# A change to a kernel

A Trainium2 kernel in Tile for eight cores. Each change is traced through the code before it is run; then its result is given, and at the end why.

## The inputs

From the reference program:

~~~python
D_MODEL = 1024
BATCH = 1
SEQ = 256
DEPTH = 2
CHUNK = 64
N_EVEN = (DEPTH + 1) // 2
N_ODD = DEPTH // 2
CONV_DIM = D_MODEL // 2
SHORT_CONV_K = 3
HGRN_WIDTH = D_MODEL // 2
HGRN_HEAD_DIM = 128
HGRN_HEADS = HGRN_WIDTH // HGRN_HEAD_DIM
IN_SPLITS = [CONV_DIM, 2 * CONV_DIM, 3 * CONV_DIM,
             3 * CONV_DIM + HGRN_WIDTH, 3 * CONV_DIM + 2 * HGRN_WIDTH,
             3 * CONV_DIM + 3 * HGRN_WIDTH]
IN_PROJ_DIM = 3 * CONV_DIM + 4 * HGRN_WIDTH
CONF_K = 31
D_FF = 2816
N_EXPERTS = 8
TOP_K = 2
D_FF_EXPERT = 3584
EPS = 1e-6
kernel_name = "hybrid_shortconv_hgrn2_conformer_moe"
_drawn_inputs = setup_float32
def setup_float32(seed: int = 0) -> dict:
    key = jax.random.key(0)
    ks = jax.random.split(key, 32)
    D = D_MODEL
    nrm = lambda k, shape, fan_in: jax.random.normal(k, shape, jnp.float32) * (fan_in ** -0.5)
    gain = lambda k, shape: 1.0 + 0.02 * jax.random.normal(k, shape, jnp.float32)
    small = lambda k, shape: 0.01 * jax.random.normal(k, shape, jnp.float32)
    return {
        'x': jax.random.normal(ks[0], (BATCH, SEQ, D), jnp.float32),
        'ev_norm_mix': gain(ks[1], (N_EVEN, D)),
        'ev_w_in': nrm(ks[2], (N_EVEN, D, IN_PROJ_DIM), D),
        'ev_conv_w': nrm(ks[3], (N_EVEN, SHORT_CONV_K, CONV_DIM), SHORT_CONV_K),
        'hgrn_lower_bounds': 0.1 * jax.random.normal(ks[4], (DEPTH + 1, HGRN_WIDTH), jnp.float32),
        'ev_gnorm': gain(ks[5], (N_EVEN, HGRN_HEAD_DIM)),
        'ev_w_out': nrm(ks[6], (N_EVEN, D, D), D),
        'ev_norm_ffn': gain(ks[7], (N_EVEN, D)),
        'ev_ffn_w1': nrm(ks[8], (N_EVEN, D, D_FF), D),
        'ev_ffn_w3': nrm(ks[9], (N_EVEN, D, D_FF), D),
        'ev_ffn_w2': nrm(ks[10], (N_EVEN, D_FF, D), D_FF),
        'od_norm_mix': gain(ks[11], (N_ODD, D)),
        'od_w_pw1': nrm(ks[12], (N_ODD, D, 2 * D), D),
        'od_b_pw1': small(ks[13], (N_ODD, 2 * D)),
        'od_w_dw': nrm(ks[14], (N_ODD, CONF_K, D), CONF_K),
        'od_b_dw': small(ks[15], (N_ODD, D)),
        'od_ln_g': gain(ks[16], (N_ODD, D)),
        'od_ln_b': small(ks[17], (N_ODD, D)),
        'od_w_pw2': nrm(ks[18], (N_ODD, D, D), D),
        'od_b_pw2': small(ks[19], (N_ODD, D)),
        'od_norm_ffn': gain(ks[20], (N_ODD, D)),
        'od_router': nrm(ks[21], (N_ODD, D, N_EXPERTS), D),
        'od_moe_w1': nrm(ks[22], (N_ODD, N_EXPERTS, D, D_FF_EXPERT), D),
        'od_moe_w3': nrm(ks[23], (N_ODD, N_EXPERTS, D, D_FF_EXPERT), D),
        'od_moe_w2': nrm(ks[24], (N_ODD, N_EXPERTS, D_FF_EXPERT, D), D_FF_EXPERT),
        'final_norm': gain(ks[25], (D,)),
    }
def setup_float32(seed=0):
    import zlib
    import numpy as np
    out = dict(_drawn_inputs(seed))
    spreads = {}
    factors = {'ev_norm_ffn': 2.796,
     'od_b_pw1': 26.824,
     'od_b_dw': 3.247,
     'od_ln_b': 38.491,
     'od_b_pw2': 5.549,
     'od_norm_ffn': 2.941,
     'final_norm': 22.2,
     'od_ln_g': 2.863,
     'ev_gnorm': 2.939}
    for name, (base, spread) in spreads.items():
        noise = np.random.default_rng([zlib.crc32(name.encode()), seed]).standard_normal(out[name].shape)
        drawn = base * np.exp(spread * noise) if base else spread * noise
        out[name] = __import__('jax').numpy.asarray(drawn.astype(out[name].dtype))
    for name, factor in factors.items():
        out[name] = (out[name] * factor).astype(out[name].dtype)
    return out
def setup_inputs():
    return {k: jnp.asarray(v).astype(jnp.bfloat16) for k, v in setup_float32(0).items()}
~~~

## The kernel

This version passes the check below. Lines that stand in the diff are not repeated here, as marked.

~~~python
from concourse import mybir
import concourse.bass as bass
S8 = ("core_a", "core_b", "hbm")
F32 = mybir.dt.float32
F16 = mybir.dt.float16
BF16 = mybir.dt.bfloat16
I32 = mybir.dt.int32
AF = mybir.ActivationFunctionType
OP = mybir.AluOpType
EPS = 1e-6
def input_shard_spec():
    return {
        "ev_w_out": (None, None, S8),
        "ev_ffn_w1": (None, None, S8),
        "ev_ffn_w3": (None, None, S8),
        "ev_ffn_w2": (None, S8, None),
        "od_moe_w1": (None, S8, None, None),
        "od_moe_w3": (None, S8, None, None),
        "od_moe_w2": (None, S8, None, None),
    }
def kernel(tc, ins, outs):
    nc = tc.nc
    G = [list(range(8))]
    V, A, P, T, SP = nc.vector, nc.scalar, nc.gpsimd, nc.tensor, nc.sync
    pid = nc.partition_id()
    head = pid // 2
# ... lines 27 to 59 stand in the diff
            A.activation(out, tmp, AF.Exp, scale=-0.5)
        def sigm(out, z, tmp, scale=1.0, negbias=0.0):
# ... lines 62 to 126 stand in the diff
                for t in range(2):
# ... lines 128 to 134 stand in the diff
            for k in range(8):
                mm(p[:, 0:256], w[:, k, :], xg[:, k, :], k == 0, k == 7)
            return p
        pf = proj(wf, "pf")
        pss = bank("pss")
        for k in range(8):
            mm(pss[:, 0:256], ones[:], sq[:, k, :], k == 0, k == 7)
# ... lines 142 to 149 stand in the diff
        for t in range(2):
            for k in range(8):
# ... lines 152 to 185 stand in the diff
        Ac = et("Ac", (128, 3))
        V.tensor_tensor(out=Ac[:].unsqueeze(2), in0=bb4[:, 1:4, 31:32], in1=bb4[:, 0:3, 31:32], op=OP.subtract)
        A.activation(Ac[:], Ac[:], AF.Exp)
        E1 = et("E1")
        E2 = et("E2")
        D1f = D1[:].rearrange("p c l -> p (c l)")
        A.activation(E2[:], D1f, AF.Exp, scale=-1.0)
        A.activation(E1[:], D1f, AF.Exp)
        qn = et("qn")
        V.tensor_tensor(out=qn[:], in0=pq[:, 0:256], in1=Rb, op=OP.mult)
        kt = et("kt")
        V.tensor_tensor(out=kt[:], in0=kk_[:], in1=E2[:], op=OP.mult)
        qt = et("qt")
        V.tensor_tensor(out=qt[:], in0=qn[:], in1=E1[:], op=OP.mult)
        vs = et("vs", (128, 2, 128))
        vz = et("vz", (128, 2, 2, 128))
        V.memset(vz[:], 0.0)
        for t in range(2):
            V.tensor_scalar_mul(vs[:, t, :], pvv[:, t * 128:t * 128 + 128], R[:, 256 + t:257 + t])
            for h in range(2):
                V.tensor_copy(vz[64 * h:64 * h + 64, t, h, :], vs[64 * h:64 * h + 64, t, :])
        pkt = bank("pkt")
        for t in range(2):
            T.transpose(pkt[:, t * 128:t * 128 + 128], kt[:, t * 128:t * 128 + 128], identf[:])
        kT = et("kT", (128, 2, 128))
        A.activation(kT[:].rearrange("p t d -> p (t d)"), pkt[:, 0:256], AF.Copy)
        psc = bank("psc")
        for c in range(4):
            t, h = c // 2, c % 2
            mm(psc[64 * h:64 * h + 64, t * 64:t * 64 + 64], kt[:, 64 * c:64 * c + 64], qt[:, 64 * c:64 * c + 64], True, True)
        sm = et("sm", (128, 2, 128))
        V.memset(sm[:], 0.0)
        for h in range(2):
            V.copy_predicated(out=sm[64 * h:64 * h + 64, :, 64 * h:64 * h + 64], mask=mask[64 * h:64 * h + 64], data=psc[64 * h:64 * h + 64, 0:128].rearrange("p (a b) -> p a b", a=2))
        pu = bank("pu")
        mm(pu[:, 0:256], kT[:, 0, :], vz[:, 0].rearrange("p h e -> p (h e)"), True, True)
        mm(pu[:, 256:384], kT[:, 1, :], vz[:, 1, 0, :], True, True)
        Sp = et("Sp", (128, 3, 128))
        V.tensor_scalar_mul(Sp[:, 0, :], pu[:, 0:128], Ac[:, 0:1])
        SA = et("SA", (128, 2, 128))
        for c in (1, 2):
            V.tensor_scalar_mul(SA[:, c - 1, :], Sp[:, c - 1, :], Ac[:, c:c + 1])
            V.scalar_tensor_tensor(out=Sp[:, c, :], in0=pu[:, c * 128:c * 128 + 128], scalar=Ac[:, c:c + 1], in1=SA[:, c - 1, :], op0=OP.mult, op1=OP.add)
        po = bank("po")
        for t in range(2):
            mm(po[:, 128 * t:128 * t + 128], vs[:, t, :], sm[:, t, :], True, False, skip_group_check=True)
            for c in (2 * t, 2 * t + 1):
                if c:
                    mm(po[:, 64 * c:64 * c + 64], Sp[:, c - 1, :], qt[:, 64 * c:64 * c + 64], False, c == 2 * t + 1, skip_group_check=True)
        osq = et("osq", dt=BF16)
        A.activation(osq[:], po[:, 0:256], AF.Square)
        pso = bank("pso")
        mm(pso[:, 0:256], ones[:], osq[:], True, True)
        Ro = et("Ro")
        Rot = et("Rot")
        rstd(Ro[:], pso[:, 0:256], 128, Rot[:])
        yT = et("yT", dt=F16)
        zbg = et("zbg")
        V.tensor_tensor(out=zbg[:], in0=pbg[:, 0:256], in1=Rb, op=OP.mult)
        sgg = et("sgg")
# ... lines 246 to 252 stand in the diff
        R2 = et("R2")
        V.tensor_tensor(out=R2[0:64, :], in0=Rb[0:64, :], in1=Rb[0:64, :], op=OP.mult)
        ax2 = et("ax2")
        V.tensor_tensor(out=ax2[0:64, :], in0=pac[0:64, 0:256], in1=R2[0:64, :], op=OP.mult)
        cx = et("cx", (128, 258))
        V.memset(cx[0:64, 0:2], 0.0)
# ... lines 259 to 291 stand in the diff
        for r in range(8):
            mm(ph[:, 0:256], wo[:, r, :], Yg[:, r, :], False, r == 7, skip_group_check=True)
        h1s = et("h1s", dt=F16)
# ... lines 295 to 362 stand in the diff
        up = et("up", (128, 286), F16)
        V.memset(up[:, 0:30], 0.0)
        V.scalar_tensor_tensor(out=up[:, 30:286], in0=zc[:, 0, :], scalar=VT[:, 96:97], in1=sc_[:], op0=OP.add, op1=OP.mult)
        pcv = bank("pcv")
        for j in range(31):
# ... lines 368 to 391 stand in the diff
        Rl = et("Rl", (128, 32))
        Rlt = et("Rlt", (128, 32))
        rstd(Rl[:], pvr[:, 0:32], 1024, Rlt[:])
        zn = et("zn", (128, 8, 32))
        V.tensor_tensor(out=zn[:], in0=xc[:], in1=b32(VT[:, 24:32]), op=OP.mult)
# ... lines 397 to 424 stand in the diff
        lg = et("lg", (32, 8))
        V.tensor_copy(lg[:], pl[0:32, 0:8])
        m8 = et("m8", (32, 8))
        V.max(out=m8[:], in_=lg[:])
        le = et("le", (32, 8))
        V.tensor_scalar(out=le[:], in0=lg[:], scalar1=m8[:, 0:1], scalar2=None, op0=OP.subtract)
        A.activation(le[:], le[:], AF.Exp)
        gs = et("gs", (32, 8))
# ... lines 433 to 484 stand in the diff
        hf = et("hf", (128, 8, 32))
        V.tensor_tensor(out=hf[:].rearrange("p m t -> p (m t)"), in0=pfin[:, 0:256], in1=h3[:].rearrange("p m t -> p (m t)"), op=OP.add)
        sqf = et("sqf", (128, 8, 32), BF16)
        A.activation(sqf[:], hf[:], AF.Square)
        pfs = colsum(sqf, "pfs")
        Rn = et("Rn", (128, 32))
        Rnt = et("Rnt", (128, 32))
        rstd(Rn[:], pfs[:, 0:32], 1024, Rnt[:])
# ... lines 493 to 499 stand in the diff
                T.transpose(pT[0:32, m * 128:m * 128 + 128], of[:, 4 * j + m, :], identf[:])
            if j == 0:
# ... lines 502 to 508 stand in the diff
~~~

## The check

Each version is built for the chip and then run in the instruction-level simulator with its race detector on. The run must end, and the outputs must be finite and agree with the reference within bounds. A version can fail by a data race, a semaphore race, a deadlock, NaN or inf, wrong values, a read of memory that it has not written, or a refusal by the build. The simulator fills memory that was never written with NaN and refuses most reads of bytes that still belong to an earlier tile. Tile gives a tile its slot at its first write; tiles of one tag take their slots in the order in which the code first writes them, while other ready work may be reordered; a deadlock over slots is found when the kernel is built.

## Change 1, to the kernel above

~~~diff
--- before.py
+++ after.py
@@ -27,33 +27,64 @@
     def mm(out, lhsT, rhs, start, stop, **kw):
         T.matmul(out, lhsT=lhsT, rhs=rhs, start=start, stop=stop, **kw)
     with (
-        tc.sbuf_pool(name="cst", bufs=1) as cst,
-        tc.sbuf_pool(name="keep", bufs=1) as kp,
-        tc.sbuf_pool(name="work", bufs=2) as wk,
-        tc.sbuf_pool(name="wts", bufs=1) as wp,
+        tc.sbuf_pool(name="sb", bufs=1) as sb,
         tc.psum_pool(name="ps", bufs=8) as pp,
     ):
+        class Region:
+            def __init__(self, base, size):
+                self.base, self.size, self.cur = base, size, 0
+            def at(self, off, size):
+                return Region(self.base + off, size)
+            def __call__(self, shape, dt, name):
+                n = 1
+                for d in shape[1:]:
+                    n *= d
+                n = (n * mybir.dt.size(dt) + 31) // 32 * 32
+                assert self.cur + n <= self.size, (name, self.cur, n, self.size)
+                t = sb.tile(list(shape), dt, name=name, offset=self.base + self.cur)
+                self.cur += n
+                return t
+        rA = Region(0, 16 * 7168)
+        rB = Region(16 * 7168, 57344)
+        rH = Region(172032, 16384)
+        rK = Region(188416, 212800 - 188416)
+        KT = 7168
+        rS1 = rA.at(7 * KT, 9 * KT)
+        rF, rC = rA.at(14 * KT, KT), rA.at(15 * KT, KT)
+        q0, q1, q2, q3 = (rB.at(14336 * i, 14336) for i in range(4))
+        home = {}
+        for reg, names in (
+            (q0, "w13 wo xo"), (q1, "w2f pw1 Yg"), (q2, "dg Pf uT"), (q3, "H1 sqh Pr up cv Cg"),
+            (rF, "zz0 zz1 st ss pr"), (rC, "Rh Rht zc sc_ tc_"),
+            (rK, "wr wrb yT h1s h1o h2s H2 nbg iota ltri"),
+            (rH, "pw2"),
+        ):
+            for n in names.split():
+                home[n] = reg
+        cur = [rS1]
+        def AL(shape, dt, name):
+            return home.get(name, cur[0])(shape, dt, name)
         def bank(name, dt=F32):
             return pp.tile([128, 512 if dt == F32 else 1024], dt, tag="b", name=name)
         A.preload_act_table_set("natural_log_exp_and_others")
-        identf = cst.tile([128, 128], F32, name="identf")
+        identf = rK([128, 128], F32, "identf")
         P.memset(identf[:], 1.0)
         P.affine_select(out=identf[:], in_=identf[:], pattern=[[1, 128]], compare_op=OP.is_equal, fill=0.0, base=0, channel_multiplier=-1)
-        identb = cst.tile([128, 128], BF16, name="identb")
+        identb = rK([128, 128], BF16, "identb")
         V.tensor_copy(identb[:], identf[:])
-        ident16 = cst.tile([128, 128], F16, name="ident16")
+        ident16 = rK([128, 128], F16, "ident16")
         V.tensor_copy(ident16[:], identf[:])
-        ones = cst.tile([128, 128], BF16, name="ones")
+        ones = rK([128, 128], BF16, "ones")
         V.memset(ones[:], 1.0)
-        onesf = cst.tile([128, 256], F32, name="onesf")
+        onesf = AL([128, 256], F32, "onesf")
         V.memset(onesf[:], 1.0)
-        epst = cst.tile([128, 1], F32, name="epst")
+        epst = rK([128, 1], F32, "epst")
         V.memset(epst[:], EPS)
-        maskf = cst.tile([128, 2, 64], F32, name="maskf")
+        maskf = AL([128, 2, 64], F32, "maskf")
         P.memset(maskf[:], 1.0)
         for h in range(2):
             P.affine_select(out=maskf[64 * h:64 * h + 64], in_=maskf[64 * h:64 * h + 64], pattern=[[0, 2], [1, 64]], compare_op=OP.is_ge, fill=0.0, base=0, channel_multiplier=-1)
-        mask = cst.tile([128, 2, 64], I32, name="mask")
+        mask = AL([128, 2, 64], I32, "mask")
         V.tensor_copy(mask[:], maskf[:])
         def rstd(out, ss, n, tmp):
             A.activation(tmp, ss, AF.Ln, bias=epst[0:tmp.shape[0], :], scale=1.0 / n)
@@ -62,65 +93,82 @@
             A.activation(tmp, z, AF.Exp, scale=-scale, bias=negbias)
             A.activation(tmp, tmp, AF.Ln, bias=1.0)
             A.activation(out, tmp, AF.Exp, scale=-1.0)
-        def phase(name):
-            cm = tc.sbuf_pool(name=name, bufs=1, reuse_waits="tile")
-            return cm, cm.__enter__()
-        phc, ep = phase("ph1")
-        xt = ep.tile([128, 2, 1024], BF16, name="xt")
+        xt = AL([128, 2, 1024], BF16, "xt")
         for t in range(2):
             SP.dma_start(out=xt[:, t, :], in_=ins["x"][0, 128 * t:128 * t + 128, :])
-        Vr = cst.tile([128, 128], BF16, name="Vr")
+        Vr = rK([128, 128], BF16, "Vr")
         V.memset(Vr[:], 0.0)
-        for i, n in enumerate(["ev_norm_mix", "ev_norm_ffn", "od_norm_mix", "od_ln_g", "od_ln_b", "od_b_pw2", "od_norm_ffn"]):
-            A.dma_start(out=Vr[8 * i:8 * i + 8, :], in_=ins[n][0].rearrange("(k p) -> k p", p=128))
-        A.dma_start(out=Vr[56:64, :], in_=ins["final_norm"][:].rearrange("(k p) -> k p", p=128))
-        A.dma_start(out=Vr[64:95, :], in_=ins["od_w_dw"][0, :, bass.ds(pid * 128, 128)])
-        A.dma_start(out=Vr[95:96, :], in_=ins["od_b_dw"][:, bass.ds(pid * 128, 128)])
-        A.dma_start(out=Vr[96:97, :], in_=ins["od_b_pw1"][:, bass.ds(pid * 128, 128)])
-        A.dma_start(out=Vr[97:98, :], in_=ins["od_b_pw1"][:, bass.ds(pid * 128 + 1024, 128)])
+        A.dma_start(out=Vr[0:8, :], in_=ins["ev_norm_mix"][0].rearrange("(k p) -> k p", p=128))
         A.dma_start(out=Vr[98:101, :], in_=ins["hgrn_lower_bounds"][:, bass.ds(head * 128, 128)])
         A.dma_start(out=Vr[101:102, 64:128], in_=ins["ev_gnorm"][:, bass.ds((pid % 2) * 64, 64)])
         A.dma_start(out=Vr[102:105, 0:64], in_=ins["ev_conv_w"][0, :, bass.ds(pid * 64, 64)])
+        Vq = rK([128, 128], BF16, "Vq")
+        V.memset(Vq[:], 0.0)
         win = ins["ev_w_in"][0]
         def wload(t, off, n):
             SP.dma_start(out=t, in_=win[:, bass.ds(off, n)].rearrange("(k p) n -> p k n", p=128))
-        wf = ep.tile([128, 8, 128], BF16, name="wf")
+        wf = AL([128, 8, 128], BF16, "wf")
         wload(wf[:], head * 128 + 2048, 128)
-        wq = ep.tile([128, 8, 128], BF16, name="wq")
+        wq = AL([128, 8, 128], BF16, "wq")
         wload(wq[:], head * 128 + 1536, 128)
-        wi = ep.tile([128, 8, 128], BF16, name="wi")
+        wi = AL([128, 8, 128], BF16, "wi")
         wload(wi[:, :, 0:64], pid * 64 + 2624 - (pid % 2) * 128, 64)
         wload(wi[:, :, 64:128], pid * 64 + 2560, 64)
-        wac = ep.tile([128, 8, 128], BF16, name="wac")
+        wac = AL([128, 8, 128], BF16, "wac")
         wload(wac[:, :, 0:64], pid * 64, 64)
         wload(wac[:, :, 64:128], pid * 64 + 1024, 64)
-        wbg = ep.tile([128, 8, 128], BF16, name="wbg")
+        wbg = AL([128, 8, 128], BF16, "wbg")
         wload(wbg[:, :, 0:64], pid * 64 + 512, 64)
         wload(wbg[:, :, 64:128], pid * 64 + 3072, 64)
-        xo = wp.tile([128, 2, 128], BF16, name="xo")
-        SP.dma_start(out=xo[:], in_=ins["x"][0, :, bass.ds(pid * 128, 128)].rearrange("(t p) n -> p t n", p=128))
-        wo = wp.tile([128, 8, 128], BF16, name="wo")
+        for i, n in enumerate(["ev_norm_ffn", "od_norm_mix", "od_ln_g", "od_ln_b", "od_b_pw2", "od_norm_ffn"]):
+            SP.dma_start(out=Vq[8 * i + 8:8 * i + 16, :], in_=ins[n][0].rearrange("(k p) -> k p", p=128))
+        SP.dma_start(out=Vq[56:64, :], in_=ins["final_norm"][:].rearrange("(k p) -> k p", p=128))
+        SP.dma_start(out=Vq[64:95, :], in_=ins["od_w_dw"][0, :, bass.ds(pid * 128, 128)])
+        SP.dma_start(out=Vq[95:96, :], in_=ins["od_b_dw"][:, bass.ds(pid * 128, 128)])
+        SP.dma_start(out=Vq[96:97, :], in_=ins["od_b_pw1"][:, bass.ds(pid * 128, 128)])
+        SP.dma_start(out=Vq[97:98, :], in_=ins["od_b_pw1"][:, bass.ds(pid * 128 + 1024, 128)])
+        bulk = []
+        def bload(out, in_):
+            d = SP.dma_start(out=out, in_=in_)
+            if len(bulk) >= 3:
+                tc.add_manual_dep(d.ins, bulk[-3].ins.name, mybir.DependencyInfo(mybir.DependencyClass.Sync, mybir.DependencyReason.DATA), reason="bulk window")
+            bulk.append(d)
+        xo = AL([128, 2, 128], BF16, "xo")
+        bload(xo[:], ins["x"][0, :, bass.ds(pid * 128, 128)].rearrange("(t p) n -> p t n", p=128))
+        wo = AL([128, 8, 128], BF16, "wo")
         for h in range(2):
-            SP.dma_start(out=wo[64 * h:64 * h + 64], in_=ins["ev_w_out"][0, 512 * h:512 * h + 512, :].rearrange("(r p) n -> p r n", p=64))
-        w13 = wp.tile([128, 8, 2, 352], BF16, name="w13")
+            bload(wo[64 * h:64 * h + 64], ins["ev_w_out"][0, 512 * h:512 * h + 512, :].rearrange("(r p) n -> p r n", p=64))
+        w13 = AL([128, 8, 2, 352], BF16, "w13")
         for j, n in enumerate(["ev_ffn_w1", "ev_ffn_w3"]):
-            SP.dma_start(out=w13[:, :, j, :], in_=ins[n][0].rearrange("(k p) n -> p k n", p=128))
-        w2f = wp.tile([128, 3, 1024], BF16, name="w2f")
-        SP.dma_start(out=w2f[:, 0:2, :], in_=ins["ev_ffn_w2"][0, 0:256, :].rearrange("(k p) n -> p k n", p=128))
-        SP.dma_start(out=w2f[0:96, 2, :], in_=ins["ev_ffn_w2"][0, 256:352, :])
-        pw1 = wp.tile([128, 8, 2, 128], BF16, name="pw1")
+            bload(w13[:, :, j, :], ins[n][0].rearrange("(k p) n -> p k n", p=128))
+        w2f = AL([128, 3, 1024], BF16, "w2f")
+        bload(w2f[:, 0:2, :], ins["ev_ffn_w2"][0, 0:256, :].rearrange("(k p) n -> p k n", p=128))
+        bload(w2f[0:96, 2, :], ins["ev_ffn_w2"][0, 256:352, :])
+        pw1 = AL([128, 8, 2, 128], BF16, "pw1")
         for j in range(2):
-            SP.dma_start(out=pw1[:, :, j, :], in_=ins["od_w_pw1"][0, :, bass.ds(pid * 128 + 1024 * j, 128)].rearrange("(k p) n -> p k n", p=128))
-        pw2 = wp.tile([128, 8, 1024], BF16, name="pw2")
-        SP.dma_start(out=pw2[:], in_=ins["od_w_pw2"][0].rearrange("(k p) n -> p k n", p=128))
-        wrb = wp.tile([128, 8, 8], BF16, name="wrb")
-        SP.dma_start(out=wrb[:], in_=ins["od_router"][0].rearrange("(k p) n -> p k n", p=128))
+            bload(pw1[:, :, j, :], ins["od_w_pw1"][0, :, bass.ds(pid * 128 + 1024 * j, 128)].rearrange("(k p) n -> p k n", p=128))
+        wrb = AL([128, 8, 8], BF16, "wrb")
+        bload(wrb[:], ins["od_router"][0].rearrange("(k p) n -> p k n", p=128))
+        W1 = [None] * 8
+        W3 = [None] * 8
+        def wtile(k, which):
+            (W1 if which == 0 else W3)[k] = t = rA.at((8 * which + k) * KT, KT)([128, 3584], BF16, f"wm{which}{k}")
+            src = ins["od_moe_w3" if which else "od_moe_w1"][0, 0]
+            for h in range(2):
+                bload(t[:, 1792 * h:1792 * h + 1792], src[128 * k:128 * k + 128, 1792 * h:1792 * h + 1792])
+        for k in range(4):
+            wtile(k, 0)
+        pw2 = AL([128, 8, 1024], BF16, "pw2")
+        for h in range(4):
+            bload(pw2[:, 2 * h:2 * h + 2, :], ins["od_w_pw2"][0, 256 * h:256 * h + 256, :].rearrange("(k p) n -> p k n", p=128))
+        for k in range(4, 7):
+            wtile(k, 0)
         pv = bank("pv", BF16)
         T.transpose(pv[:, 0:128], Vr[:], identb[:])
-        VT = cst.tile([128, 128], F32, name="VT")
-        V.tensor_copy(VT[:], pv[:, 0:128])
-        xg = ep.tile([128, 8, 256], F16, name="xg")
-        sq = ep.tile([128, 8, 256], BF16, name="sq")
+        VS = rK([128, 128], F32, "VS")
+        V.tensor_copy(VS[:], pv[:, 0:128])
+        xg = AL([128, 8, 256], F16, "xg")
+        sq = AL([128, 8, 256], BF16, "sq")
         for kb in range(2):
             pt = bank("pt", BF16)
             for kk in range(4):
@@ -128,7 +176,7 @@
                     T.transpose(pt[:, kk * 256 + t * 128:kk * 256 + t * 128 + 128], xt[:, t, (kb * 4 + kk) * 128:(kb * 4 + kk) * 128 + 128], identb[:])
             for kk in range(4):
                 k = kb * 4 + kk
-                V.tensor_scalar_mul(xg[:, k, :], pt[:, kk * 256:kk * 256 + 256], VT[:, k:k + 1])
+                V.tensor_scalar_mul(xg[:, k, :], pt[:, kk * 256:kk * 256 + 256], VS[:, k:k + 1])
             A.activation(sq[:, kb * 4:kb * 4 + 4, :].rearrange("p k t -> p (k t)"), pt[:], AF.Square)
         def proj(w, name):
             p = bank(name)
@@ -142,8 +190,8 @@
         for t in range(2):
             for k in range(8):
                 mm(pss[:, 256 + t:257 + t], sq[:, k, t * 128:t * 128 + 128], ones[:, 0:1], k == 0, k == 7)
-        R = ep.tile([128, 258], F32, name="R")
-        Rtmp = ep.tile([128, 258], F32, name="Rtmp")
+        R = AL([128, 258], F32, "R")
+        Rtmp = AL([128, 258], F32, "Rtmp")
         rstd(R[:], pss[:, 0:258], 1024, Rtmp[:])
         pq = proj(wq, "pq")
         pvv = bank("pvv")
@@ -152,34 +200,34 @@
                 mm(pvv[:, t * 128:t * 128 + 128], xg[:, k, t * 128:t * 128 + 128], wi[:, k, :], k == 0, k == 7)
         pac = proj(wac, "pac")
         pbg = proj(wbg, "pbg")
-        lbm = cst.tile([128, 1], F32, name="lbm")
-        V.tensor_tensor(out=lbm[:], in0=VT[:, 98:99], in1=VT[:, 99:100], op=OP.max)
-        V.tensor_tensor(out=lbm[:], in0=lbm[:], in1=VT[:, 100:101], op=OP.max)
-        lbe = cst.tile([128, 3], F32, name="lbe")
-        V.tensor_scalar(out=lbe[:], in0=VT[:, 98:101], scalar1=lbm[:], scalar2=None, op0=OP.subtract)
-        lbs = cst.tile([128, 1], F32, name="lbs")
+        lbm = rK([128, 1], F32, "lbm")
+        V.tensor_tensor(out=lbm[:], in0=VS[:, 98:99], in1=VS[:, 99:100], op=OP.max)
+        V.tensor_tensor(out=lbm[:], in0=lbm[:], in1=VS[:, 100:101], op=OP.max)
+        lbe = rK([128, 3], F32, "lbe")
+        V.tensor_scalar(out=lbe[:], in0=VS[:, 98:101], scalar1=lbm[:], scalar2=None, op0=OP.subtract)
+        lbs = rK([128, 1], F32, "lbs")
         A.activation(lbe[:], lbe[:], AF.Exp, accum_out=lbs[:])
         V.reciprocal(lbs[:], lbs[:])
-        lb = cst.tile([128, 1], F32, name="lb")
+        lb = rK([128, 1], F32, "lb")
         V.tensor_tensor(out=lb[:], in0=lbe[:, 0:1], in1=lbs[:], op=OP.mult)
-        oml = cst.tile([128, 1], F32, name="oml")
+        oml = rK([128, 1], F32, "oml")
         V.tensor_scalar(out=oml[:], in0=lb[:], scalar1=-1.0, scalar2=1.0, op0=OP.mult, op1=OP.add)
+        noml = rK([128, 1], F32, "noml")
+        V.tensor_scalar(out=noml[:], in0=lb[:], scalar1=1.0, scalar2=None, op0=OP.subtract)
         def et(name, shape=(128, 256), dt=F32):
-            return ep.tile(list(shape), dt, name=name)
+            return AL(shape, dt, name)
         Rb = R[:, 0:256]
         zf = et("zf")
         V.tensor_tensor(out=zf[:], in0=pf[:, 0:256], in1=Rb, op=OP.mult)
         tf = et("tf")
         sg = et("sg")
         sigm(sg[:], zf[:], tf[:])
-        fg = et("fg")
-        V.tensor_scalar(out=fg[:], in0=sg[:], scalar1=oml[:], scalar2=lb[:], op0=OP.mult, op1=OP.add)
         lf = et("lf")
-        A.activation(lf[:], fg[:], AF.Ln)
+        A.activation(lf[:], sg[:], AF.Ln, scale=oml[:], bias=lb[:])
         bb = et("bb")
         V.tensor_tensor_scan(bb[:], onesf[:], lf[:], 0.0, op0=OP.mult, op1=OP.add)
         kk_ = et("kk_")
-        V.tensor_scalar(out=kk_[:], in0=fg[:], scalar1=-1.0, scalar2=1.0, op0=OP.mult, op1=OP.add)
+        V.tensor_scalar(out=kk_[:], in0=sg[:], scalar1=noml[:], scalar2=oml[:], op0=OP.mult, op1=OP.add)
         bb4 = bb[:].rearrange("p (c l) -> p c l", l=64)
         D1 = et("D1", (128, 4, 64))
         V.tensor_tensor(out=D1[:], in0=bb4, in1=bb4[:, :, 31:32].broadcast_to([128, 4, 64]), op=OP.subtract)
@@ -246,7 +294,7 @@
         gt_ = et("gt_")
         sigm(sgg[64:128, :], zbg[64:128, :], gt_[64:128, :])
         wg = et("wg")
-        V.scalar_tensor_tensor(out=wg[64:128, :], in0=zbg[64:128, :], scalar=VT[64:128, 101:102], in1=sgg[64:128, :], op0=OP.mult, op1=OP.mult)
+        V.scalar_tensor_tensor(out=wg[64:128, :], in0=zbg[64:128, :], scalar=VS[64:128, 101:102], in1=sgg[64:128, :], op0=OP.mult, op1=OP.mult)
         orn = et("orn")
         V.tensor_tensor(out=orn[64:128, :], in0=po[64:128, 0:256], in1=Ro[64:128, :], op=OP.mult)
         V.tensor_tensor(out=yT[64:128, :], in0=orn[64:128, :], in1=wg[64:128, :], op=OP.mult)
@@ -259,33 +307,42 @@
         V.tensor_tensor(out=cx[0:64, 2:258], in0=ax2[0:64, :], in1=pac[64:128, 0:256], op=OP.mult)
         cva = et("cva")
         cvb = et("cvb")
-        V.tensor_scalar_mul(cva[0:64, :], cx[0:64, 2:258], VT[0:64, 104:105])
-        V.scalar_tensor_tensor(out=cvb[0:64, :], in0=cx[0:64, 1:257], scalar=VT[0:64, 103:104], in1=cva[0:64, :], op0=OP.mult, op1=OP.add)
-        V.scalar_tensor_tensor(out=cva[0:64, :], in0=cx[0:64, 0:256], scalar=VT[0:64, 102:103], in1=cvb[0:64, :], op0=OP.mult, op1=OP.add)
-        V.tensor_tensor(out=yT[0:64, :], in0=cva[0:64, :], in1=zbg[0:64, :], op=OP.mult)
-        def allgather(dst, src, pat="R p f -> S p R f"):
+        V.tensor_scalar_mul(cva[0:64, :], cx[0:64, 2:258], VS[0:64, 104:105])
+        V.scalar_tensor_tensor(out=cvb[0:64, :], in0=cx[0:64, 1:257], scalar=VS[0:64, 103:104], in1=cva[0:64, :], op0=OP.mult, op1=OP.add)
+        V.scalar_tensor_tensor(out=cva[0:64, :], in0=cx[0:64, 0:256], scalar=VS[0:64, 102:103], in1=cvb[0:64, :], op0=OP.mult, op1=OP.add)
+        last_y = V.tensor_tensor(out=yT[0:64, :], in0=cva[0:64, :], in1=zbg[0:64, :], op=OP.mult)
+        pv2 = bank("pv2", BF16)
+        T.transpose(pv2[:, 0:128], Vq[:], identb[:])
+        VT = rK([128, 128], F32, "VT")
+        A.activation(VT[:], pv2[:, 0:128], AF.Copy)
+        nbg = rK([128, 1], F32, "nbg")
+        P.tensor_scalar_mul(nbg[:], VT[:, 97:98], -1.0)
+        dg = AL([128, 31, 128], BF16, "dg")
+        for j in range(31):
+            P.tensor_scalar_mul(dg[:, j, :], identb[:], VT[:, 64 + j:65 + j])
+        for k in range(8):
+            P.tensor_scalar_mul(pw1[:, k].rearrange("p j n -> p (j n)").bitcast(F16), pw1[:, k].rearrange("p j n -> p (j n)"), VT[:, 16 + k:17 + k])
+        iota = AL([128, 256], F16, "iota")
+        P.iota(iota[:], pattern=[[1, 256]], base=0, channel_multiplier=0, allow_small_or_imprecise_dtypes=True)
+        ltri = AL([128, 128], BF16, "ltri")
+        P.memset(ltri[:], 1.0)
+        P.affine_select(out=ltri[:], in_=ltri[:], pattern=[[1, 128]], compare_op=OP.is_gt, fill=0.0, base=0, channel_multiplier=-1)
+        def allgather(dst, src, pat="R p f -> S p R f", sizes=None):
             with tc.collective(replica_groups=G, shared_outs=[dst], sems=1) as cc:
-                inc = cc.remote_dma_broadcast_einops(dst, src, remote_sem=cc.sems[0], repeat=pat)
+                inc = cc.remote_dma_broadcast_einops(dst, src, remote_sem=cc.sems[0], repeat=pat, sizes=sizes)
                 cc.wait_inc(cc.sems[0], inc, acquire=[dst])
         def alltoall(dst, src):
             with tc.collective(replica_groups=G, shared_outs=[dst], sems=1) as cc:
                 inc = cc.remote_dma_broadcast_einops(dst, src, remote_sem=cc.sems[0], rearrange="R p S c -> S p R c")
                 cc.wait_inc(cc.sems[0], inc, acquire=[dst])
-        for k in range(8):
-            V.tensor_scalar_mul(w13[:, k].rearrange("p j n -> p (j n)").bitcast(F16), w13[:, k].rearrange("p j n -> p (j n)"), VT[:, 8 + k:9 + k])
-        for k in range(8):
-            V.tensor_scalar_mul(pw1[:, k].rearrange("p j n -> p (j n)").bitcast(F16), pw1[:, k].rearrange("p j n -> p (j n)"), VT[:, 16 + k:17 + k])
-        dg = wp.tile([128, 31, 128], BF16, name="dg")
-        for j in range(31):
-            V.tensor_scalar_mul(dg[:, j, :], identb[:], VT[:, 64 + j:65 + j])
-        wr = wp.tile([128, 8, 8], F32, name="wr")
-        V.tensor_copy(wr[:], wrb[:])
-        yTk = kp.tile([128, 256], F16, name="yTk")
-        V.tensor_copy(yTk[:], yT[:])
-        phc.__exit__(None, None, None)
-        phc, ep = phase("ph2")
-        Yg = ep.tile([128, 8, 256], F16, name="Yg")
-        allgather(Yg[:], yTk[:])
+        cur[0] = None
+        Yg = AL([128, 8, 256], F16, "Yg")
+        allgather(Yg[:], yT[:])
+        with tc.issue_after(last_y.ins):
+            for k in range(8):
+                V.tensor_scalar_mul(w13[:, k].rearrange("p j n -> p (j n)").bitcast(F16), w13[:, k].rearrange("p j n -> p (j n)"), VT[:, 8 + k:9 + k])
+            wr = AL([128, 8, 8], F32, "wr")
+            V.tensor_copy(wr[:], wrb[:])
         ph = bank("ph")
         for t in range(2):
             mm(ph[:, t * 128:t * 128 + 128], xo[:, t, :], identb[:], t == 0, False, skip_group_check=True)
@@ -295,68 +352,67 @@
         V.tensor_copy(h1s[:], ph[:, 0:256])
         h1o = et("h1o")
         A.activation(h1o[:], ph[:, 0:256], AF.Copy)
-        def stats(H, name):
-            s = ep.tile([128, 8, 256], BF16, name="sqh" + name)
-            A.activation(s[:, 0:4, :], H[:, 0:4, :], AF.Square)
-            V.tensor_tensor(out=s[:, 4:8, :], in0=H[:, 4:8, :], in1=H[:, 4:8, :], op=OP.mult)
-            p = bank("pst" + name)
+        for k in range(7, 8):
+            wtile(k, 0)
+        for k in range(0, 6):
+            wtile(k, 1)
+        sqh = AL([128, 8, 256], BF16, "sqh")
+        Rh, Rht = et("Rh"), et("Rht")
+        def stats(H):
+            A.activation(sqh[:, 0:4, :], H[:, 0:4, :], AF.Square)
+            V.tensor_tensor(out=sqh[:, 4:8, :], in0=H[:, 4:8, :], in1=H[:, 4:8, :], op=OP.mult)
+            p = bank("pst")
             for k in range(8):
-                mm(p[:, 0:256], ones[:], s[:, k, :], k == 0, k == 7)
-            r = et("Rh" + name)
-            rt = et("Rht" + name)
-            rstd(r[:], p[:, 0:256], 1024, rt[:])
-            return r
-        H1 = ep.tile([128, 8, 256], F16, name="H1")
+                mm(p[:, 0:256], ones[:], sqh[:, k, :], k == 0, k == 7)
+            rstd(Rh[:], p[:, 0:256], 1024, Rht[:])
+        H1 = AL([128, 8, 256], F16, "H1")
         allgather(H1[:], h1s[:])
-        uT = ep.tile([128, 3, 256], F16, name="uT")
-        Rf = None
+        uT = AL([128, 3, 256], F16, "uT")
         MT = [(0, 128), (128, 128), (256, 96)]
-        pzs = []
+        zzs = [AL([128, 2, 256], F32, f"zz{i}") for i in range(2)]
+        st, ss, pr = et("st"), et("ss"), et("pr")
         for mi, (m0, ms) in enumerate(MT):
             pz = bank("pz")
             for j in range(2):
                 for k in range(8):
                     mm(pz[0:ms, j * 256:j * 256 + 256], w13[:, k, j, m0:m0 + ms].bitcast(F16), H1[:, k, :], k == 0, k == 7)
-            if Rf is None:
-                Rf = stats(H1, "f")
-            zz = wk.tile([128, 2, 256], F32, name="zz")
-            V.tensor_tensor(out=zz[0:ms], in0=pz[0:ms, :].rearrange("p (j t) -> p j t", j=2), in1=Rf[0:ms, :].unsqueeze(1).broadcast_to([ms, 2, 256]), op=OP.mult)
-            st = wk.tile([128, 256], F32, name="st")
-            ss = wk.tile([128, 256], F32, name="ss")
+            if mi == 0:
+                stats(H1)
+            zz = zzs[mi % 2]
+            V.tensor_tensor(out=zz[0:ms], in0=pz[0:ms, :].rearrange("p (j t) -> p j t", j=2), in1=Rh[0:ms, :].unsqueeze(1).broadcast_to([ms, 2, 256]), op=OP.mult)
             sigm(ss[0:ms, :], zz[0:ms, 0, :], st[0:ms, :])
-            pr = wk.tile([128, 256], F32, name="pr")
             V.tensor_tensor(out=pr[0:ms, :], in0=zz[0:ms, 0, :], in1=zz[0:ms, 1, :], op=OP.mult)
             V.tensor_tensor(out=uT[0:ms, mi, :], in0=pr[0:ms, :], in1=ss[0:ms, :], op=OP.mult)
-        Pf = ep.tile([128, 8, 256], F16, name="Pf")
+        wtile(6, 1)
+        Pf = AL([128, 8, 256], F16, "Pf")
         for j in range(4):
             pp2 = bank("pp2")
-            for d in range(2):
-                D = 2 * j + d
+            for dd in range(2):
+                D = 2 * j + dd
                 for mi, (m0, ms) in enumerate(MT):
-                    mm(pp2[:, d * 256:d * 256 + 256], w2f[0:ms, mi, D * 128:D * 128 + 128], uT[0:ms, mi, :], mi == 0, mi == 2)
+                    mm(pp2[:, dd * 256:dd * 256 + 256], w2f[0:ms, mi, D * 128:D * 128 + 128], uT[0:ms, mi, :], mi == 0, mi == 2)
             o_ = Pf[:, 2 * j:2 * j + 2, :].rearrange("p d t -> p (d t)")
             if j % 2 == 0:
                 V.tensor_copy(o_, pp2[:])
             else:
                 A.activation(o_, pp2[:], AF.Copy)
-        Pr = ep.tile([128, 8, 256], F16, name="Pr")
+        Pr = AL([128, 8, 256], F16, "Pr")
         alltoall(Pr[:], Pf[:])
         ph2 = bank("ph2")
         for r in range(8):
             mm(ph2[:, 0:256], ident16[:], Pr[:, r, :], r == 0, r == 7)
         h2s = et("h2s", dt=F16)
         V.tensor_tensor(out=h2s[:], in0=ph2[:, 0:256], in1=h1o[:], op=OP.add)
-        H2 = ep.tile([128, 8, 256], F16, name="H2")
+        H2off = rK.cur
+        H2 = AL([128, 8, 256], F16, "H2")
         allgather(H2[:], h2s[:])
         pz = bank("pzc")
         for j in range(2):
             for k in range(8):
                 mm(pz[:, j * 256:j * 256 + 256], pw1[:, k, j, :].bitcast(F16), H2[:, k, :], k == 0, k == 7)
-        Rc = stats(H2, "c")
+        stats(H2)
         zc = et("zc", (128, 2, 256))
-        V.tensor_tensor(out=zc[:], in0=pz[:].rearrange("p (j t) -> p j t", j=2), in1=Rc[:].unsqueeze(1).broadcast_to([128, 2, 256]), op=OP.mult)
-        nbg = cst.tile([128, 1], F32, name="nbg")
-        V.tensor_scalar_mul(nbg[:], VT[:, 97:98], -1.0)
+        V.tensor_tensor(out=zc[:], in0=pz[:].rearrange("p (j t) -> p j t", j=2), in1=Rh[:].unsqueeze(1).broadcast_to([128, 2, 256]), op=OP.mult)
         sc_ = et("sc_")
         tc_ = et("tc_")
         sigm(sc_[:], zc[:, 1, :], tc_[:], negbias=nbg[:])
@@ -368,24 +424,43 @@
             mm(pcv[:, 0:256], dg[:, j, :], up[:, j:j + 256], j == 0, j == 30)
         cv = et("cv", dt=F16)
         V.tensor_scalar(out=cv[:], in0=pcv[:, 0:256], scalar1=VT[:, 95:96], scalar2=None, op0=OP.add)
-        Cg = ep.tile([128, 8, 32], F16, name="Cg")
+        Cg = AL([128, 8, 32], F16, "Cg")
         alltoall(Cg[:], cv[:].rearrange("p (s c) -> p s c", s=8))
-        h2b = kp.tile([128, 8, 32], F32, name="h2b") if True else et("h2b", (128, 8, 32))
+        wtile(7, 1)
+        W2 = [None] * 28
+        w2src = ins["od_moe_w2"][0, 0]
+        def w2quarter(i):
+            t = rB.at(14336 * i, 14336)([128, 7, 1024], BF16, f"wm2{i}")
+            for a, n in ((0, 2), (2, 2), (4, 2), (6, 1)):
+                f = 7 * i + a
+                bload(t[:, a:a + n, :], w2src[128 * f:128 * f + 128 * n, :].rearrange("(k p) n -> p k n", p=128))
+            for a in range(7):
+                W2[7 * i + a] = t[:, a, :]
+        for i in range(3):
+            w2quarter(i)
+        h2b = rK([128, 8, 32], F32, "h2b")
         V.tensor_tensor(out=h2b[:], in0=H2[:, :, bass.ds(pid * 32, 32)], in1=VT[:, 40:48].unsqueeze(2).broadcast_to([128, 8, 32]), op=OP.add)
-        def colsum(src, name, w=None):
+        h3 = rK([128, 8, 32], F32, "h3")
+        Xs = rK([32, 1032], BF16, "Xs")
+        Xtoff = rK.cur
+        Xt = rK([128, 2, 1032], BF16, "Xt")
+        cur[0] = rK.at(rK.cur, rK.size - rK.cur)
+        def colsum(src, name):
             p = bank(name)
             for k in range(8):
-                mm(p[:, 0:32], ones[:] if w is None else w, src[:, k, :], k == 0, k == 7)
+                mm(p[:, 0:32], ones[:], src[:, k, :], k == 0, k == 7)
             return p
         def b8(ap):
             return ap.unsqueeze(1).broadcast_to([128, 8, 32])
         def b32(ap):
             return ap.unsqueeze(2).broadcast_to([128, 8, 32])
         pmu = colsum(Cg, "pmu")
+        Tmp0 = rK.cur + cur[0].cur
         mu = et("mu", (128, 32))
         V.tensor_scalar_mul(mu[:], pmu[:, 0:32], 1.0 / 1024)
         xc = et("xc", (128, 8, 32))
         V.tensor_tensor(out=xc[:], in0=Cg[:], in1=b8(mu[:]), op=OP.subtract)
+        w2quarter(3)
         sqc = et("sqc", (128, 8, 32), BF16)
         A.activation(sqc[:], xc[:], AF.Square)
         pvr = colsum(sqc, "pvr")
@@ -397,28 +472,28 @@
         V.tensor_tensor(out=zn[:], in0=zn[:], in1=b8(Rl[:]), op=OP.mult)
         V.tensor_tensor(out=zn[:], in0=zn[:], in1=b32(VT[:, 32:40]), op=OP.add)
         sl = et("sl", (128, 8, 32))
-        slt = et("slt", (128, 8, 32))
-        sigm(sl[:], zn[:], slt[:])
+        sigm(sl[:], zn[:], xc[:])
         zl = et("zl", (128, 8, 32), F16)
         V.tensor_tensor(out=zl[:], in0=zn[:], in1=sl[:], op=OP.mult)
         pp3 = bank("pp3")
         for m in range(8):
             for r in range(8):
                 mm(pp3[:, m * 32:m * 32 + 32], pw2[:, r, m * 128:m * 128 + 128], zl[:, r, :], r == 0, r == 7)
-        h3 = kp.tile([128, 8, 32], F32, name="h3")
         V.tensor_tensor(out=h3[:].rearrange("p m t -> p (m t)"), in0=pp3[:, 0:256], in1=h2b[:].rearrange("p m t -> p (m t)"), op=OP.add)
-        sq3 = et("sq3", (128, 8, 32), BF16)
-        A.activation(sq3[:], h3[:], AF.Square)
-        p3 = colsum(sq3, "p3")
-        R3 = et("R3", (128, 32))
-        R3t = et("R3t", (128, 32))
-        rstd(R3[:], p3[:, 0:32], 1024, R3t[:])
-        hg = et("hg", (128, 8, 32))
+        A.activation(sqc[:], h3[:], AF.Square)
+        p3 = colsum(sqc, "p3")
+        rstd(Rl[:], p3[:, 0:32], 1024, Rlt[:])
+        hg, hn = xc, sl
         V.tensor_tensor(out=hg[:], in0=h3[:], in1=b32(VT[:, 48:56]), op=OP.mult)
-        hn = et("hn", (128, 8, 32))
-        V.tensor_tensor(out=hn[:], in0=hg[:], in1=b8(R3[:]), op=OP.mult)
-        hs = et("hs", (128, 8, 32), BF16)
-        V.tensor_copy(hs[:], hn[:])
+        V.tensor_tensor(out=hn[:], in0=hg[:], in1=b8(Rl[:]), op=OP.mult)
+        for j in range(2):
+            pT = bank("pTx")
+            for m in range(4):
+                T.transpose(pT[0:32, m * 128:m * 128 + 128], hn[:, 4 * j + m, :], identf[:])
+            if j == 0:
+                V.tensor_copy(Xs[:, 0:512], pT[0:32, :])
+            else:
+                A.activation(Xs[:, 512:1024], pT[0:32, :], AF.Copy)
         pl = bank("pl")
         for k in range(8):
             mm(pl[0:32, 0:8], hn[:, k, :], wr[:, k, :], k == 0, k == 7)
@@ -433,52 +508,102 @@
         gsum = et("gsum", (32, 1))
         V.scalar_tensor_tensor(out=gs[:], in0=lg[:], scalar=m8[:, 1:2], in1=le[:], op0=OP.is_ge, op1=OP.mult, accum_out=gsum[:])
         V.reciprocal(gsum[:], gsum[:])
-        V.tensor_scalar_mul(gs[:], gs[:], gsum[:])
-        gd = et("gd", (32, 8, 32), F16)
-        V.tensor_tensor(out=gd[:], in0=identf[0:32, 0:32].unsqueeze(1).broadcast_to([32, 8, 32]), in1=gs[:].unsqueeze(2).broadcast_to([32, 8, 32]), op=OP.mult)
-        pg = bank("pg")
-        mm(pg[:, 0:256], ones[0:32, :], gd[:].rearrange("p e t -> p (e t)"), True, True)
-        gb = et("gb", (128, 8, 32), F16)
-        V.tensor_copy(gb[:].rearrange("p e t -> p (e t)"), pg[:, 0:256])
-        X = kp.tile([128, 8, 8, 32], BF16, name="X")
-        GB = kp.tile([128, 8, 32], F16, name="GB")
-        allgather(X[:].rearrange("p r k t -> p r (k t)"), hs[:].rearrange("p k t -> p (k t)"))
-        alltoall(GB[:], gb[:])
+        V.tensor_scalar_mul(Xs[:, 1024:1032].bitcast(F16), gs[:], gsum[:])
+        allgather(Xt[:], Xs[:], "R (p t) c -> S (R p) t c", sizes={"p": 16, "t": 2})
         A.preload_act_table_set("silu_and_others")
-        phc.__exit__(None, None, None)
-        w1 = ins["od_moe_w1"][0, 0]
-        w3 = ins["od_moe_w3"][0, 0]
-        w2 = ins["od_moe_w2"][0, 0]
-        with tc.sbuf_pool(name="moe", bufs=1) as mp:
-            hT = mp.tile([128, 28, 256], BF16, name="hT")
+        gate = et("gate", (128, 2))
+        V.tensor_copy(gate[:].unsqueeze(2), Xt[:, :, 1024:1032].bitcast(F16)[:, :, bass.ds(pid, 1)])
+        sel = et("sel", (128, 2))
+        V.tensor_scalar(out=sel[:], in0=gate[:], scalar1=0.0, scalar2=None, op0=OP.is_gt)
+        s2 = et("s2", (128, 1), BF16)
+        V.tensor_tensor(out=s2[:], in0=sel[:, 0:1], in1=sel[:, 1:2], op=OP.add)
+        pn = bank("pn")
+        mm(pn[:, 0:1], ltri[:], s2[:], True, True)
+        mm(pn[0:1, 2:3], ones[:, 0:1], s2[:], True, True)
+        cnt = et("cnt", (1, 1), I32)
+        V.tensor_scalar(out=cnt[:], in0=pn[0:1, 2:3], scalar1=1.0, scalar2=None, op0=OP.max)
+        reg = T.value_load(cnt[0:1, 0:1], min_val=1, max_val=256)
+        msh = T.move_shape([T.shape_register(0)], [[(1, reg)]])
+        pos = et("pos", (128, 2))
+        V.tensor_scalar(out=pos[:, 0:1], in0=pn[:, 0:1], scalar1=1.0, scalar2=None, op0=OP.add)
+        V.tensor_tensor(out=pos[:, 1:2], in0=pos[:, 0:1], in1=sel[:, 0:1], op=OP.add)
+        V.tensor_tensor(out=pos[:], in0=pos[:], in1=sel[:], op=OP.mult)
+        V.tensor_scalar(out=pos[:], in0=pos[:], scalar1=1.0, scalar2=None, op0=OP.subtract)
+        cur[0] = rK.at(Tmp0, 5120)
+        Pm = AL([128, 2, 256], BF16, "Pm")
+        Pg = AL([128, 2, 256], BF16, "Pg")
+        for t in range(2):
+            V.tensor_scalar(out=Pm[:, t, :], in0=iota[:], scalar1=pos[:, t:t + 1], scalar2=None, op0=OP.is_equal)
+        XeT = rK.at(H2off, 4096)([128, 8, 256], BF16, "XeT")
+        for j in range(4):
+            px = bank("px")
+            for kk in range(2):
+                k = 2 * j + kk
+                for t in range(2):
+                    mm(px[:, kk * 256:kk * 256 + 256], Xt[:, t, k * 128:k * 128 + 128], Pm[:, t, :], t == 0, t == 1)
+            o_ = XeT[:, 2 * j:2 * j + 2, :].rearrange("p k n -> p (k n)")
+            if j % 2 == 0:
+                V.tensor_copy(o_, px[:])
+            else:
+                A.activation(o_, px[:], AF.Copy)
+        for t in range(2):
+            V.tensor_scalar(out=Pg[:, t, :], in0=iota[:], scalar1=pos[:, t:t + 1], scalar2=gate[:, t:t + 1], op0=OP.is_equal, op1=OP.mult)
+        PgT = AL([128, 2, 128, 2], BF16, "PgT")
+        for j in range(2):
+            pgt = bank("pgt", BF16)
+            for t in range(2):
+                T.transpose(pgt[:, t * 128:t * 128 + 128], Pg[:, t, j * 128:j * 128 + 128], identb[:])
+            V.tensor_copy(PgT[:, j].rearrange("p q t -> p t q"), pgt[:, 0:256].rearrange("p (t q) -> p t q", t=2))
+        sreg = T.shape_register(0)
+        def dyn(ap):
+            return ap.shape_from_register(sreg)
+        rH2 = rH.at(0, 14336)
+        hT = rH2([128, 28, 256], BF16, "hT")
+        sl1 = [AL([128, 256], BF16, f"sl1{i}") for i in range(2)]
+        with tc.issue_after(msh.ins):
             for f in range(28):
-                if f % 4 == 0:
-                    w1t = wk.tile([128, 8, 512], BF16, name="w1t")
-                    SP.dma_start(out=w1t[:], in_=w1[:, f * 128:f * 128 + 512].rearrange("(k p) n -> p k n", p=128))
-                    w3t = wk.tile([128, 8, 512], BF16, name="w3t")
-                    SP.dma_start(out=w3t[:], in_=w3[:, f * 128:f * 128 + 512].rearrange("(k p) n -> p k n", p=128))
                 pz = bank("pzm")
-                c0 = (f % 4) * 128
-                for j, wt in enumerate((w1t, w3t)):
+                for j, W in enumerate((W1, W3)):
                     for k in range(8):
-                        mm(pz[:, j * 256:j * 256 + 256].rearrange("p (r t) -> p r t", r=8), wt[:, k, c0:c0 + 128], X[:, :, k, :], k == 0, k == 7)
-                sl1 = wk.tile([128, 256], BF16, name="sl1")
-                A.activation(sl1[:], pz[:, 0:256], AF.Silu)
-                V.tensor_tensor(out=hT[:, f, :], in0=sl1[:], in1=pz[:, 256:512], op=OP.mult)
+                        mm(dyn(pz[:, j * 256:j * 256 + 256]), W[k][:, f * 128:f * 128 + 128], dyn(XeT[:, k, :]), k == 0, k == 7)
+                A.activation(sl1[f % 2][:], pz[:, 0:256], AF.Silu)
+                V.tensor_tensor(out=hT[:, f, :], in0=sl1[f % 2][:], in1=pz[:, 256:512], op=OP.mult)
             acc = [bank(f"acc{j}") for j in range(4)]
             for f in range(28):
-                if f % 7 == 0:
-                    W2t = wk.tile([128, 7, 1024], BF16, name="W2t")
-                    SP.dma_start(out=W2t[:], in_=w2[f * 128:f * 128 + 896, :].rearrange("(k p) n -> p k n", p=128))
                 for m in range(8):
-                    mm(acc[m // 2][:, (m % 2) * 256:(m % 2) * 256 + 256], W2t[:, f % 7, m * 128:m * 128 + 128], hT[:, f, :], f == 0 and m % 2 == 0, f == 27, skip_group_check=True)
-            A.preload_act_table_set("natural_log_exp_and_others")
-            Ys = kp.tile([128, 8, 8, 32], BF16, name="Ys")
+                    mm(dyn(acc[m // 2][:, (m % 2) * 256:(m % 2) * 256 + 256]), W2[f][:, m * 128:m * 128 + 128], dyn(hT[:, f, :]), f == 0 and m % 2 == 0, f == 27, skip_group_check=True)
+        A.preload_act_table_set("natural_log_exp_and_others")
+        yE = rK.at(Xtoff, 4096)([128, 8, 256], BF16, "yE")
+        for j in range(4):
+            o_ = yE[:, 2 * j:2 * j + 2, :].rearrange("p k n -> p (k n)")
+            if j % 2 == 0:
+                V.tensor_copy(o_, acc[j][:])
+            else:
+                A.activation(o_, acc[j][:], AF.Copy)
+        yt = rA.at(0, KT)([128, 2, 1024], BF16, "yt")
+        for j in range(2):
+            py = bank("py", BF16)
             for m in range(8):
-                V.tensor_tensor(out=Ys[:, :, m, :], in0=acc[m // 2][:, (m % 2) * 256:(m % 2) * 256 + 256].rearrange("p (s t) -> p s t", s=8), in1=GB[:], op=OP.mult)
-        phc, ep = phase("ph3")
-        Yr = ep.tile([128, 8, 256], BF16, name="Yr")
+                T.transpose(py[:, m * 128:m * 128 + 128], yE[:, m, j * 128:j * 128 + 128], identb[:])
+            if j == 0:
+                V.tensor_copy(yt[:, j, :], py[:])
+            else:
+                A.activation(yt[:, j, :], py[:], AF.Copy)
+        Ys = rA.at(KT, KT)([128, 8, 8, 32], BF16, "Ys")
+        for jj in range(4):
+            pys = bank("pys")
+            for mm_ in range(2):
+                m = 2 * jj + mm_
+                for j in range(2):
+                    mm(pys[:, mm_ * 256:mm_ * 256 + 256], yt[:, j, m * 128:m * 128 + 128], PgT[:, j].rearrange("p q t -> p (q t)"), j == 0, j == 1)
+            i_ = pys[:].rearrange("p (m s t) -> p s m t", m=2, s=8)
+            if jj % 2 == 0:
+                V.tensor_copy(Ys[:, :, 2 * jj:2 * jj + 2, :], i_)
+            else:
+                A.activation(Ys[:, :, 2 * jj:2 * jj + 2, :], i_, AF.Copy)
+        Yr = rA.at(2 * KT, KT)([128, 8, 256], BF16, "Yr")
         alltoall(Yr[:], Ys[:].rearrange("p s m t -> p s (m t)"))
+        cur[0] = rA.at(3 * KT, 2 * KT)
         pfin = bank("pfin")
         for r in range(8):
             mm(pfin[:, 0:256], identb[:], Yr[:, r, :], r == 0, r == 7)
@@ -493,7 +618,7 @@
         V.tensor_tensor(out=hf[:], in0=hf[:], in1=b32(VT[:, 56:64]), op=OP.mult)
         of = et("of", (128, 8, 32))
         V.tensor_tensor(out=of[:], in0=hf[:], in1=b8(Rn[:]), op=OP.mult)
-        ot = ep.tile([32, 1024], BF16, name="ot")
+        ot = AL([32, 1024], BF16, "ot")
         for j in range(2):
             pT = bank("pT")
             for m in range(4):
@@ -502,7 +627,6 @@
                 V.tensor_copy(ot[:, 0:512], pT[0:32, :])
             else:
                 A.activation(ot[:, 512:1024], pT[0:32, :], AF.Copy)
-        og = ep.tile([32, 8, 1024], BF16, name="og")
+        og = rA.at(5 * KT, 3 * KT)([32, 8, 1024], BF16, "og")
         allgather(og[:], ot[:])
         SP.dma_start(out=outs[0][0].rearrange("(r p) n -> p r n", p=32), in_=og[:])
-        phc.__exit__(None, None, None)
~~~

### Trace

1. Hunks in order.
- Pools: the SBUF pools become one, `sb`, with byte offsets from `Region`. PSUM stays `tag="b"`, 8 banks.
- Phase 1: vectors split into `Vr`/`VS` and `Vq`/`VT`; weights go through `bload` with a three-deep window; `W1` tiles load early.
- Gates: `fg` is dropped; `lf` and `kk_` come straight from `sg`.
- After `yT`: `dg`, `pw1` scaling, `iota` and `ltri` on GpSimd; `w13` scaling under `issue_after`.
- FFN and conv: `zzs`, `sqh`, `Rh` by hand; `wtile` and `w2quarter` loads.
- Router: `Xs` and `Xt` carry tokens and gates; the core compacts its tokens.
- Expert: `dyn` matmuls with a register column count, then `yE`, `yt`, `Ys`, `Yr`.

2. Does `rK` (24384 bytes) hold its tiles?
- Identities, `ones` and `epst` make 1312; `Vr`, `Vq` 1824; `wrb` 1952; `VS` 2464; six small tiles 2656.
- `yT` 3168; `VT` 3680; `nbg` 3712; `iota` 4224; `ltri` 4480; `wr` 4736; `h1s` 5248; `h1o` 6272; `h2s` 6784, which is `H2off`.
- `H2` 10880; `h2b` 11904; `h3` 12928; `Xs` 2080 gives 15008; `Xt` 4128 gives 19136.
- 5248 bytes remain. The temporaries `mu` to `zl` take 4480, five router tiles 160, `gate` to `pos` 160: 4800. The `Tmp0` region takes 4 × 1024 = 4096 of 5120. All asserts hold.

3. Other regions.
- q0: 11264+2048+512 = 13824. q1: 6144+4096+4096 = 14336, exactly full. q2: 7936+4096+1536 = 13568. q3: 12288+576+512+512 = 13888.
- `rF`: 4096+3072 = 7168, exact. `rC`: 6144. `rS1` adds up to about 59520 of 64512. `hT` 14336 in `rH2`. The final region: 4864 of 14336.

4. Is any overlaid tile read after its successor's first write?
- `W1[7]` and `W3[0..5]` come after the last phase 1 use in code. `wtile(6, 1)` follows the last `pr`/`ss` read; `wtile(7, 1)` follows `zc` and `sc_`.
- `w2quarter(0..2)` follow `w13`, `pw1` and `dg`; `w2quarter(3)` follows `V.tensor_tensor(out=xc[:], in0=Cg[:]...)`, the last `Cg` read.
- `XeT` over `H2` follows `h2b`; `yE` over `Xt` follows the `px` matmuls. `Pm`, `Pg`, `PgT` and `sl1` cover only the first 4096 temporary bytes, while `gate`, `sel` and `pos` begin at 4640. No old reader is stranded behind a new owner.

5. Does the window deadlock? `bulk[-3]` is always an earlier load, and each load's slot waits on readers earlier in code. No cycle shows.

6. Vector rows. `Vq[8 * i + 8:...]` puts `ev_norm_ffn` at 8 and `od_norm_ffn` at 48; `final_norm` is at 56, the depthwise rows at 64. `VS` keeps rows 0–7 and 98–104. Every `VT` column read has its row in `Vq`, and both tiles are memset first.

7. Gate algebra: `scale=oml, bias=lb` gives lb + (1−lb)·sg, the old `fg`. `kk_` is sg·(lb−1) + (1−lb), equal to 1 − `fg`. The values are the same.

8. GpSimd operands: `VT`, `identb`, `pw1`, `nbg` and `dg` are all in SBUF, and `VT` is filled from `pv2` by ScalarE. The Trainium skill's PSUM page denies GpSimd any PSUM operand; none is given one.

9. Token order. `(p t)` with p=16, t=2 puts token 2q+t at partition q. `ltri[p,c]` is 1 for c>p, so `pn[:, 0:1]` is an exclusive prefix count. For token (q,0) `pos` is the prefix, for (q,1) the prefix plus `sel[:,0]`; unselected tokens give −1. `PgT` is laid out as q, t, so its columns run in token order, which suits `(m s t)`. The second `pn` matmul starts at another column after the first has stopped; clearing bits leaves the data.

10. The register. `cnt` is max(count, 1) and becomes `reg`. With two of eight experts chosen for each of 256 tokens, the counts over eight cores sum to 512, averaging 64. Every core having 256 is impossible. Take `reg` = 64.

11. What does `pz` hold? `mm(dyn(pz[:, j * 256:j * 256 + 256]), ..., dyn(XeT[:, k, :]), ...)` writes 64 columns from each half: columns 0–63 and 256–319. Then `A.activation(sl1[f % 2][:], pz[:, 0:256], AF.Silu)` reads all 256 columns, and the multiply reads `pz[:, 256:512]`. Neither operand goes through `dyn`. Could some other line fill columns 64–255 and 320–511? Between `pz = bank("pzm")` and the Silu there are only the matmuls; no memset occurs. The start flag does not help: the PSUM page states that `first_mm` clears bits over the bank, not data, and unwritten bytes keep what they had.

12. What lies in those columns at f = 0? The bank's slot comes from an earlier tile of tag `b` (`px`, `pgt`, `pn` or one before), so they are an earlier tile's bytes, or NaN fill in a bank not yet fully used. The simulator refuses the read of bytes that still belong to an earlier tile. Each of the 28 trips has the same read, since each takes a new tile.

13. Would the arithmetic tolerate stale data? The second matmul reads `dyn(hT[:, f, :])`, so bad `hT` columns go unused. The rows beyond the count in `yt` meet zero rows of `PgT`, harmless while finite. The design relies on finite leftovers, yet that does not make the read itself permitted.

14. The same happens at `acc`: columns past `reg` in each half are unwritten, and `V.tensor_copy(o_, acc[j][:])` reads all 512. NaN there would survive multiplication by zero.

15. The remaining tail: `yt`, `Ys`, `Yr` and `og` lie in dead `W1` space, and all their bytes are written before being read, given step 14.

16. Weighing: space, overlays, tables and routing close. The Silu at f = 0 reads PSUM columns that its tile never received, on every schedule, on any core with fewer than 256 tokens. It comes before the `acc` read and before any output. The forecast is a refused read of stale PSUM; the remaining doubt is whether a register-shaped write is credited with its full pattern.

Verdict before the run: it reads memory that it has not written, or goes out of bounds (chance of passing: 24 in 100).

### Result

The version read memory that it had not written, or went out of bounds.

~~~text
concourse.bass_interp.WorkerFailure: Worker process crashed during simulation: 1 (exit code 1), 2 (exit code 1), 3 (exit code 1), 4 (exit code 1), 5 (exit code 1), 6 (exit code 1), 7 (exit code 1), 8 (exit code 1)
Worker 1 raised RuntimeError: Attempt to read data for psum tensor pzm_1025 (id: 43) accessed memory that's potentially conflicting with
- pst_710 (line 68, id: 27)
- pTx_922 (line 68, id: 34)
~~~

## Trying a fix

Steps 11 and 12 found it: `pzm_1025` (id 43) still holds bytes of `pst_710` (id 27) and `pTx_922` (id 34) past the register's count. Each `pzm` and `acc` bank needs a full write first; four reused `pzm` banks need it only once.

~~~diff
--- before.py
+++ after.py
@@ -561,7 +561,10 @@
         hT = rH2([128, 28, 256], BF16, "hT")
         sl1 = [AL([128, 256], BF16, f"sl1{i}") for i in range(2)]
+        pzms = [bank(f"pzm{i}") for i in range(4)]
+        for b in pzms:
+            V.memset(b[:], 0.0)
         with tc.issue_after(msh.ins):
             for f in range(28):
-                pz = bank("pzm")
+                pz = pzms[f % 4]
                 for j, W in enumerate((W1, W3)):
                     for k in range(8):
@@ -570,4 +573,6 @@
                 V.tensor_tensor(out=hT[:, f, :], in0=sl1[f % 2][:], in1=pz[:, 256:512], op=OP.mult)
             acc = [bank(f"acc{j}") for j in range(4)]
+            for b in acc:
+                V.memset(b[:], 0.0)
             for f in range(28):
                 for m in range(8):
~~~

The memsets own all 512 columns, and the matmuls' start flag clears bits, not data, so columns past `reg` stay zero through Silu, `hT` and `yE`. Four `pzm` and four `acc` tiles take exactly eight slots; `py` waits for a release that depends on no later tile. The remaining risk is a fault hidden behind this read: a race over an offset tile or a register-shaped access, or wrong values in routing. Chance of passing: 66 in 100.

The patched version passed the check.

The run confirms that no refused read remains, in the expert loop or at the `acc` copies; it was not run on a chip. The patch cures the fault by giving every byte read an owner and a value. The `pzm` memsets change no value that reaches an output, because `dyn(hT[:, f, :])` never streams the padded columns; the `acc` memsets also end the reliance on finite leftovers. It gives up freely rotating slots: trip f + 4 reuses the bank of trip f and waits for its readers. The `pzm` and `acc` memsets were not tested apart, so the need for the latter is unproven by a run.

## Why change 1 failed

The rule is that a read of PSUM may cover only bytes that its own tile has received. A register-shaped matmul writes only up to its count, so before a full-width read the remaining columns must have been written in the same tile too. The refusal is the checker's rule; the widths come from the code.

Before the change these reads were safe, because the matmuls wrote all 256 columns of each half.

For the reported read a chip would not be harmed: the stale columns land in `hT` columns that `dyn(hT[:, f, :])` never streams. The unrepaired `acc` columns do reach `yt`, where zero rows of `PgT` cancel finite leftovers; chip not run.

The trace in hindsight. The forecast was right. Steps 11 and 12 decided it, and both hold.

The byte totals recount: 24384 less 19136 leaves 5248, `rS1` sums to 59520, and the final region to 4864. Step 10's register value of 64 was an assumed average; any count below 256 serves.

The result settles step 16's doubt: a register-shaped write is not credited with its full pattern. It also settles step 12's choice of earlier owner, which was among "one before": `pst` and `pTx`. Step 14's second fault, the full read of `acc`, was not reached in the run; the patched version removes it with its memset.

To carry over. When a matmul's output width becomes a runtime register, check that every later read of that PSUM tile covers no more columns than were written, or that the remaining columns of the read were written in that tile first, for the accumulators as well as the loop's tiles.
